# A change to a kernel

A Trainium2 kernel in Tile. Each change is traced through the code before it is run; then its result is given, and at the end why.

## The inputs

From the reference program:

~~~python
D_MODEL = 1024
BATCH = 1
SEQ = 1024
DEPTH = 1
CHUNK = 64
Q_BLOCK = 128
HEAD_DIM = 64
FOX_HEADS = 8
DSA_HEADS = 8
IDX_HEADS = 8
IDX_DIM = 32
TOPK_MAX = 256
ROPE_THETA = 500000.0
ROPE_FRACTION = 4
D_FF = 2816
N_SUBLAYERS = 3
NORM_EPS = 1e-6
FOX_WIDTH = FOX_HEADS * HEAD_DIM
DSA_WIDTH = DSA_HEADS * HEAD_DIM
IN_SIZES = (FOX_WIDTH, FOX_WIDTH, FOX_WIDTH, FOX_HEADS, DSA_WIDTH, HEAD_DIM, HEAD_DIM, IDX_HEADS * IDX_DIM, IDX_DIM, IDX_HEADS, D_MODEL, D_MODEL)
D_IN = sum(IN_SIZES)
kernel_name = 'hybrid_fox_dsa_macaron_block'
_drawn_inputs = setup_inputs
def setup_inputs(seed: int = 0) -> dict:
    key = jax.random.key(seed)
    ks = jax.random.split(key, 24)
    L = DEPTH
    def nrm(k, shape, fan_in, gain=1.0):
        return jax.random.normal(k, shape, jnp.float32) * (gain * fan_in ** -0.5)
    x = jax.random.normal(ks[0], (BATCH, SEQ, D_MODEL), jnp.float32)
    c = jax.random.normal(ks[1], (BATCH, D_MODEL), jnp.float32)
    offsets = jax.random.randint(ks[2], (BATCH, 1), 0, 1024) * CHUNK
    positions = (offsets + jnp.arange(SEQ, dtype=jnp.int32)[None, :]).astype(jnp.int32)
    ada_w = nrm(ks[3], (L, D_MODEL, 3 * N_SUBLAYERS * D_MODEL), D_MODEL, 0.5)
    ada_b = 0.02 * jax.random.normal(ks[4], (L, 3 * N_SUBLAYERS * D_MODEL), jnp.float32)
    norm_g = 1.0 + 0.05 * jax.random.normal(ks[5], (L, N_SUBLAYERS, D_MODEL), jnp.float32)
    ffn1_w1 = nrm(ks[6], (L, D_MODEL, D_FF), D_MODEL)
    ffn1_w3 = nrm(ks[7], (L, D_MODEL, D_FF), D_MODEL)
    ffn1_w2 = nrm(ks[8], (L, D_FF, D_MODEL), D_FF)
    w_in = nrm(ks[9], (L, D_MODEL, D_IN), D_MODEL)
    fox_f_bias = 2.0 + 0.1 * jax.random.normal(ks[10], (L, FOX_HEADS), jnp.float32)
    fox_qk_g = 1.0 + 0.05 * jax.random.normal(ks[11], (L, 2, HEAD_DIM), jnp.float32)
    dsa_qk_g = 1.0 + 0.05 * jax.random.normal(ks[12], (L, 2, HEAD_DIM), jnp.float32)
    w_br_fox = nrm(ks[13], (L, FOX_WIDTH, D_MODEL), FOX_WIDTH)
    w_br_dsa = nrm(ks[14], (L, DSA_WIDTH, D_MODEL), DSA_WIDTH)
    w_out = nrm(ks[15], (L, D_MODEL, D_MODEL), D_MODEL)
    ffn2_w1 = nrm(ks[16], (L, D_MODEL, D_FF), D_MODEL)
    ffn2_w3 = nrm(ks[17], (L, D_MODEL, D_FF), D_MODEL)
    ffn2_w2 = nrm(ks[18], (L, D_FF, D_MODEL), D_FF)
    return {'x': x, 'c': c, 'positions': positions, 'ada_w': ada_w, 'ada_b': ada_b,
            'norm_g': norm_g, 'ffn1_w1': ffn1_w1, 'ffn1_w3': ffn1_w3, 'ffn1_w2': ffn1_w2,
            'w_in': w_in, 'fox_f_bias': fox_f_bias, 'fox_qk_g': fox_qk_g, 'dsa_qk_g': dsa_qk_g,
            'w_br_fox': w_br_fox, 'w_br_dsa': w_br_dsa, 'w_out': w_out,
            'ffn2_w1': ffn2_w1, 'ffn2_w3': ffn2_w3, 'ffn2_w2': ffn2_w2}
def setup_inputs(seed=0):
    import zlib
    import numpy as np
    out = dict(_drawn_inputs(seed))
    spreads = {}
    factors = {'ada_b': 3.705, 'norm_g': 4.454, 'fox_f_bias': 64.0, 'fox_qk_g': 8.0, 'dsa_qk_g': 8.0}
    for name, (base, spread) in spreads.items():
        noise = np.random.default_rng([zlib.crc32(name.encode()), seed]).standard_normal(out[name].shape)
        drawn = base * np.exp(spread * noise) if base else spread * noise
        out[name] = jnp.asarray(drawn.astype(out[name].dtype))
    for name, factor in factors.items():
        out[name] = (out[name] * factor).astype(out[name].dtype)
    return out
~~~

## The kernel

This version passes the check below. Parts that the changes do not touch are left out, as marked.

~~~python
from contextlib import ExitStack
import numpy as np
import concourse.bass as bass
import concourse.tile as tile
from concourse import mybir
F32 = mybir.dt.float32
F32R = mybir.dt.float32r
BF16 = mybir.dt.bfloat16
U32 = mybir.dt.uint32
I32 = mybir.dt.int32
U16 = mybir.dt.uint16
AF = mybir.ActivationFunctionType
ALU = mybir.AluOpType
AX = mybir.AxisListType
PSUM = bass.MemoryType.PSUM
DRAM = bass.MemoryType.DRAM
D = 1024
T = 1024
FF = 2816
NF = FF // 128
H = 512
EPS = 1e-6
BIG = 1e30
# ... lines 24 to 31 left out
def split(k, hi, lo, src, act=True):
    nc = k.nc
    if act:
        nc.scalar.activation(hi, src, AF.Copy)
    else:
        nc.vector.tensor_copy(hi, src)
    nc.vector.tensor_sub(lo, src, hi.bitcast(F32))
def mm3(k, out, w_hi, w_lo, m_hi, m_lo, start, stop):
    mm = k.nc.tensor.matmul
    mm(out, w_hi, m_hi, start=start, stop=False)
    mm(out, w_hi, m_lo, start=False, stop=False)
    mm(out, w_lo, m_hi, start=False, stop=stop)
def rsqrt(k, y, v, pool, tag):
    nc = k.nc
    a = pool.tile(list(v.shape), F32, tag=tag, name=tag, bufs=2)
    nc.vector.tensor_scalar(a.bitcast(U32), v.bitcast(U32), 1, None, op0=ALU.logical_shift_right)
    nc.vector.tensor_scalar(y.bitcast(U32), a.bitcast(U32), -1.0, float(0x5F3759DF), op0=ALU.mult, op1=ALU.add)
    for _ in range(3):
# ... lines 50 to 79 stand in the diff
def norm_spread(k, r, ptile):
    rb = ptile()
    for b in range(4):
# ... lines 83 to 97 stand in the diff
            scaled(c + 1)
        t = u[c]
        nc.scalar.activation(t, t, AF.Identity, scale=k.A[:, s * 8 + c:s * 8 + c + 1],
                             bias=k.mod[:, 3 * s * 8 + c:3 * s * 8 + c + 1])
        a, b = k.h_tile(hf), k.h_tile(hf)
# ... lines 103 to 110 stand in the diff
        self.raws = [(p, n) for p, _, n in pools for _ in range(n)]
        self.i = self.j = 0
    def raw(self):
        p, n = self.raws[self.j % len(self.raws)]
        self.j += 1
        return p.tile([128, D], F32, tag="wr", name="wr", bufs=n)
    def pair(self):
        p, n = self.split[self.i % len(self.split)]
        self.i += 1
        return tuple(p.tile([128, D], F32R, tag=t, name=t, bufs=n) for t in ("wh", "wl"))
def load_w(k, src, n):
    nc = k.nc
    raw = k.w.raw()
    nc.sync.dma_start(raw[:, :n], src)
    hi, lo = k.w.pair()
    nc.scalar.activation(hi[:, :n], raw[:, :n], AF.Copy)
    k.lo_eng.tensor_sub(lo[:, :n], raw[:, :n], hi[:, :n].bitcast(F32))
    return hi, lo
def t512(k, dt=F32, name="t", home="c"):
    p, tag, n = k.homes[home]
    return p.tile([128, H], dt, tag=tag, name=name, bufs=n)
class Halves:
    def __init__(self, k, pool, halves, engines):
        self.k, self.pool, self.halves, self.engines, self.n = k, pool, halves, engines, 0
    def split(self, src):
        nc = self.k.nc
        hi, lo = (self.pool.tile([128, H], F32R, tag=t, name=t, bufs=self.halves) for t in ("wh", "wl"))
        nc.scalar.activation(hi, src, AF.Copy)
        self.engines[self.n % len(self.engines)].tensor_sub(lo, src, hi.bitcast(F32))
        self.n += 1
        return hi, lo
    def raw(self, src, i, home="c", name="wr"):
# ... lines 143 to 152 stand in the diff
def proj_t(k, ps, w, hf):
    hi, lo = w
    for c in range(8):
        cs = slice(c * 128, c * 128 + 128)
        mm3(k, ps, hi[:, cs], lo[:, cs], k.hh[hf][c], k.hl[hf][c], c == 0, c == 7)
        yield
def load_group(k, src, n):
    return [load_w(k, src[i], 2 * n) for i in range(4)]
# ... lines 161 to 168 stand in the diff
def sview(ps, w):
    n, m = chunks(w)
# ... lines 171 to 218 left out
    x1 = x[:, :, :, 0:half]
# ... lines 220 to 228 left out
NA = 432
O_IK, O_DK, O_DV, O_IW, O_FF = 256, 288, 352, 416, 424
def group_a(k, w, tk, dst, ptile):
    ps = ptile()
    proj_n(k, ps[:, :NA], w, NA, tk)
    k.nc.scalar.activation(dst, ps[:, :NA], AF.Copy)
# ... lines 235 to 238 left out
    nc.vector.tensor_reduce(v, sq, axis=AX.X, op=ALU.add)
# ... lines 240 to 253 left out
    sq = tmp.tile([128, T], F32, tag="ir", name="dksq", bufs=2)[:, 0:512]
# ... lines 255 to 280 left out
    for hf in range(2):
# ... lines 282 to 302 left out
    for hf in range(2):
# ... lines 304 to 307 left out
    for h0 in (0, 2, 4, 6):
# ... lines 309 to 343 left out
    f = lambda nm: tmp.tile([128, 6], F32, name="tk" + nm, bufs=1)
# ... lines 345 to 352 left out
        lo, hi = s16[:, :, 0], s16[:, :, 1]
        hs[qb], ls[qb] = (tmp.tile([128, n], U16, name=f"tk{x}{qb}") for x in "hl")
        a = tmp.tile([128, T], U16, tag="tka", name="tka", bufs=1)[:, :n]
        nc.vector.tensor_scalar(a, hi, 32768.0, 65535.0, op0=ALU.is_ge, op1=ALU.mult)
# ... lines 357 to 390 left out
    ku, kl, m = (tmp.tile([128, 6], U32, name="tk" + x, bufs=1) for x in ("ku", "kl", "m"))
# ... lines 392 to 403 left out
        e, y = (tmp.tile([128, T], BF16, tag="tk" + x, name="tk" + x, bufs=1)[:, :w] for x in "ey")
# ... lines 405 to 410 left out
        nc.vector.tensor_scalar(y, s, t, BIG, op0=ALU.is_lt, op1=ALU.mult)
# ... lines 412 to 417 left out
def group(k, src, n, ptile, wide, done, weight=1.9):
    if not wide:
        w = load_group(k, src, n)
        for tk in range(8):
# ... lines 422 to 427 left out
    ps = []
    for i in range(4):
        hi, lo = next(src)
        for tk in range(8):
# ... lines 432 to 443 left out
def squares(k, tmp, v, t, tk):
    sq = tmp.tile([128, 512], F32, tag="fsq", name="fsq", bufs=1)
    k.nc.scalar.activation(sq.rearrange("p (a b) -> p a b", a=2), t[:, tk - 1:tk + 1, 0:256], AF.Square)
    k.nc.vector.tensor_reduce(v[:, tk - 1:tk + 1, :], sq.rearrange("p (a b c) -> p a b c", a=2, b=4), axis=AX.X,
                              op=ALU.add)
def fox_group(k, p, tmp, src, pr, ptile, wide=False):
# ... lines 450 to 452 left out
    def done(tk, ps):
        nc.scalar.activation(t[:, tk, :], ps[:, :384], AF.Copy)
        if tk % 2:
            later(k, 1, lambda: squares(k, tmp, v, t, tk))
# ... lines 457 to 464 left out
    def done(tk, ps):
        nc.scalar.activation(t[:, tk, :], ps[:, :256], AF.Copy)
        if tk % 2:
            later(k, 1, lambda: squares(k, tmp, v, t, tk))
# ... lines 469 to 477 left out
def later(k, n, fn):
    k.tails.append((k.now + n, fn))
# ... lines 480 to 486 left out
    def __init__(self, k, parts, n):
        self.k, self.parts, self.q, self.n = k, list(parts), [], n
        self.fill(n)
# ... lines 490 to 497 left out
def gates(k, ws, hf, tmp, ptile, fine=1):
# ... lines 499 to 502 left out
        ps = ptile()
# ... lines 504 to 508 left out
        nc.scalar.activation(t, ps, AF.Tanh, scale=0.5)
        later(k, 2, lambda b=b, t=t: nc.sync.dma_start(k.d_gate[b, :, hf * H:hf * H + H], t))
# ... lines 511 to 522 left out
    for hf in range(2):
# ... lines 524 to 526 left out
        sl = slice(hf * H, hf * H + H)
# ... lines 528 to 543 left out
    for hf in range(2):
# ... lines 545 to 547 left out
        sl = slice(hf * H, hf * H + H)
# ... lines 549 to 569 left out
        ps = ps2()
# ... lines 571 to 581 left out
        nc.vector.tensor_tensor_reduce(pview(t, w), sview(ps, w), pview(hd.addend(qb), w), op0=ALU.add, op1=ALU.min,
                                       scale=1.0, scalar=3e38, accum_out=mn[:, 0:1])
# ... lines 584 to 591 left out
    py = ps_y()
# ... lines 593 to 602 left out
    last = None
# ... lines 604 to 621 left out
        last = (g, hi, lo)
# ... lines 623 to 629 left out
    t = k.ap0.tile([128, 8, 128], F32, tag="nat", name="nat", bufs=2)
# ... lines 631 to 668 left out
def attention(k, p, kind, npairs, out, ps2, ps_t, ps_y):
    pend = None
    yield from pair_heads(k, p, kind, 0, ps_t, out)
    for pr in range(npairs):
        heads = k.ready
        prep = pair_heads(k, p, kind, pr + 1, ps_t, out) if pr + 1 < npairs else iter(())
        for hi, hd in enumerate(heads):
            for j in range(4):
# ... lines 677 to 679 left out
                pend = (hd, j, hd.pr)
                if hi == 1:
                    for _ in range(2):
                        next(prep, None)
# ... lines 684 to 809 stand in the diff
    def pair(src, home="c"):
        a, b = t512(k, F32R, "h", home), t512(k, F32R, "h", home)
        split(k, a, b, src)
# ... lines 813 to 825 left out
    t3 = []
    def first(c):
        b12, b22, b11 = x[c][1], x[c + 4][1], x[c][0]
        t, t2 = t512(k, name="t3"), t512(k, name="t2")
        nc.vector.tensor_sub(t, b22, b12)
        t3.append(t)
        nc.vector.tensor_add(t2, b11, t)
        return pair(t2, "h1"), t2
    k.B["t2"], t2 = [], []
    def more(c):
        a, b = first(c)
        k.B["t2"].append(a)
        t2.append(b)
    for c in range(4):
        apply(c)
        apply(c + 4)
        if c:
            more(c - 1)
# ... lines 844 to 856 stand in the diff
    yield
OPERANDS = ("b11", "b21", "b22", "t1", "t2", "t3", "t4")
class UpPair:
    def __init__(self, k, i, w13, wq, bank, d_g):
# ... lines 861 to 874 stand in the diff
            sub(self.s2[m], self.a22[m], self.a21[m])
    def sum14(self, eng):
# ... lines 877 to 881 left out
        ps = self.bank()
# ... lines 883 to 886 left out
    def tile(self):
        return t512(self.k, name="z")
# ... lines 889 to 891 left out
    def steps(self):
# ... lines 893 to 911 left out
            result(m, "b11", plus(tile(), product(self.a12[m], "b21"), u[m]))
# ... lines 913 to 917 left out
            v[m] = plus(tile(), product(self.a21[m], "t3"), u[m])
# ... lines 919 to 921 left out
            result(m, "b22", plus(tile(), ps, v[m]))
# ... lines 923 to 927 left out
        for m in range(2):
            result(m, "b12", plus(u[m], product(self.a12[m], "b22"), u[m]))
            if m == 1:
                t = tile()
                nc.vector.tensor_sub(t, g["b22"], g["b12"])
# ... lines 933 to 935 left out
                t2 = tile()
                nc.vector.tensor_add(t2, g["b11"], t)
                store("t2", t2)
                t4 = tile()
                nc.vector.tensor_sub(t4, g["b21"], t2)
# ... lines 941 to 951 stand in the diff
            nc.sync.dma_start(d, t)
    for i, n in order:
        p = pairs[i]
        if n == (8 if i < 2 else 4):
            p.sum14(nc.vector if i < 2 else nc.gpsimd)
        if n == 5 and HEAD - 1 <= i < PAIRS - 1:
# ... lines 958 to 964 stand in the diff
            ahead()
        next(p.run)
        k.up_step += 1
# ... lines 968 to 983 stand in the diff
        i, half = (q, n[0] == "a" and n[1] == "2") if n[2] == "1" else (q + PAIRS, n[1] == "2")
        self.a[n][q] = self.wq.raw(self.w2[i], int(half), self.homes.pop(0), "a")
    def loads(self, upto):
        while self.loaded < min(upto, 7 * PAIRS):
            p, q = divmod(self.loaded, PAIRS)
            for n in (("a11",), ("a12", "a21"), ("a22",), (), (), (), ())[p]:
                self.load_a(n, q)
            t = self.g[p, q] = t512(self.k, name="g")
            self.k.nc.sync.dma_start(t, self.d_g[q, OPERANDS.index(self.ORDER[p][1])])
            for n, m in {0: [(q - 5, 0)] if q >= 5 else [], 2: [(q, 1)], 3: [(4 + q, 1), (4 + q, 0)]}.get(p, []):
                if n < (4 if p < 3 else 8):
                    t = self.x[n][m] = t512(self.k, name="xc")
                    self.x_in(t, n, m)
            self.loaded += 1
# ... lines 998 to 1000 left out
            nc.vector.tensor_sub(a["a11"], a["a11"], a["a21"])
        elif n == "s2":
            t = self.a["s2"][q] = t512(self.k, name="s2")
            nc.vector.tensor_sub(t, a["a22"], a["a11"])
        elif n == "s1":
            nc.vector.tensor_add(a["a21"], a["a21"], a["a22"])
        elif n == "s4":
            nc.vector.tensor_sub(a["a12"], a["a12"], a["s2"])
    def add(self, i, j, d, ps):
        k, db = self.k, 4 * i + d
        t = self.x[db][j]
        k.nc.vector.scalar_tensor_tensor(t, ps, k.G[:, self.s * 8 + db:self.s * 8 + db + 1], t, op0=ALU.mult, op1=ALU.add)
    def out(self, p, d, ps):
        u, add, done, nc = self.u, self.add, self.done, self.k.nc
# ... lines 1015 to 1024 left out
        elif p == 3:
            nc.vector.tensor_add(u[d], ps, u[d])
# ... lines 1027 to 1042 stand in the diff
            ops = []
            def mms(d, q):
                w, m = ops[q]
                c = slice(d * 128, d * 128 + 128)
# ... lines 1047 to 1052 stand in the diff
                w = self.wq.split(self.a[first][q])
                ops.append((w, self.wq.split(self.g.pop((p, q)))))
                if early not in (None, "s2"):
# ... lines 1056 to 1058 left out
                        mms(d, q)
            for d in range(4):
# ... lines 1061 to 1067 stand in the diff
        for pr in range(4):
            a = p.tile([128, T], F32R, tag="yw", name="yh", bufs=16)
            b = p.tile([128, T], F32R, tag="yw", name="yl", bufs=16)
            for hf in range(2):
                sl = slice(hf * H, hf * H + H)
                t = k.h_tile(hf, F32)
                nc.sync.dma_start(t, k.d_y[br][pr][:, sl])
                split(k, a[:, sl], b[:, sl], t)
# ... lines 1076 to 1082 stand in the diff
                for hf in range(2):
                    ps[br, i, hf] = q = pt1()
                    for kb in range(4):
                        sl = slice(hf * H, hf * H + H)
                        a, b = y[br * 4 + kb]
                        mm3(k, q, *part4(w[i], br * 4 + kb), a[:, sl], b[:, sl], kb == 0, kb == 3)
        for i in range(2):
# ... lines 1090 to 1096 stand in the diff
                nc.gpsimd.tensor_add(t[0], t[0], t[1])
                a, b = k.h_tile(hf), k.h_tile(hf)
                split(k, a, b, t[0])
                m[hf][d0 + i] = (a, b)
    return m
def mixer_out(k, m, x, wout, pt1, steps):
    nc = k.nc
    raws = []
# ... lines 1105 to 1111 left out
        hf, d2 = n // 8, n % 8
        w = [k.wq.split(t) for t in raws[n]]
        load(n + 3)
        ps = pt1()
        for db in range(8):
            mm3(k, ps, *part4(w, db), *m[hf][db], db == 0, db == 7)
        xs = x[d2][hf]
# ... lines 1119 to 1123 left out
    at = [0] * len(gens)
# ... lines 1125 to 1129 left out
    for g, _ in gens:
        for _ in g:
            pass
def beside(gen, n, main, total):
    done, sum_ = 0, 0.0
# ... lines 1135 to 1139 left out
    for _ in gen:
        pass
def at(main, gen, steps):
    for i, w in enumerate(main):
        if i in steps:
            next(gen, None)
        yield w
    for _ in gen:
        pass
# ... lines 1149 to 1156 left out
def chain(*gens):
    for g in gens:
        yield from g
def layer(tc, xT, c, pos, ada_w, ada_b, ng, inv, w13a, w2a, w_a, w_f, w_q, w_g, fb, fg, dg, wbr, wout, w13b, w2b, out):
    with ExitStack() as es:
        k = K()
        k.nc = nc = tc.nc
        def pool(stack, name, **kw):
            if kw.get("space") != DRAM:
                kw["reuse_waits"] = "tile"
            return stack.enter_context(tc.tile_pool(name=name, bufs=1, **kw))
        k.c = pool(es, "const")
        h1s = ExitStack()
        hp = [None, pool(h1s, "h1")]
        k.h_tile = lambda hf, dt=F32R: hp[hf].tile([128, H], dt, tag="h", name="h", bufs=16)
        dp = pool(es, "dram", space=DRAM)
        k.ada_w = ada_w
        cst = lambda shape, dt, nm: k.c.tile(shape, dt, name=nm)
        def const_in(shape, nm, src):
            t = cst(shape, F32, nm)
            nc.sync.dma_start(t, src)
            return t
# ... lines 1179 to 1181 left out
        k.ones_col = cst([128, 1], F32, "ones_col")
        nc.vector.memset(k.ones_col, 1.0)
        k.ident = cst([128, 128], F32, "ident")
        k.ident_r = cst([128, 128], F32R, "ident_r")
        k.ident_b = cst([128, 128], BF16, "ident_b")
        k.causal_b = cst([128, 128], BF16, "causal_b")
        k.mod = cst([128, 72], F32, "mod")
        k.A = cst([128, 24], F32, "A")
        k.G = cst([128, 24], F32, "G")
# ... lines 1191 to 1198 stand in the diff
        k.d_dkv = dram([128, 8, 128], "d_dkv")
        k.d_f = dram([8, T], "d_f")
        k.d_qkv = [dram([128, 8, 384], f"d_qkv{i}") for i in range(4)]
        k.d_dq = [dram([128, 8, 128], f"d_dq{i}") for i in range(4)]
# ... lines 1203 to 1258 stand in the diff
                nc.vector.tensor_scalar(k.g_dq, k.g_dq, -0.125, None, op0=ALU.mult)
                g2 = const_in([128, 2], "g2", fg)
                k.g_fk = g2[:, 1:2]
# ... lines 1262 to 1293 stand in the diff
        k.mask = {qb: sp.tile([128, (qb + 1) * 128], BF16, name=f"mk{qb}") for qb in range(2)}
        for qb in range(2):
# ... lines 1296 to 1298 left out
        with ExitStack() as ph:
            fp = pool(ph, "fox")
            ip = pool(ph, "idx")
            pp = pool(ph, "ps2", space=PSUM)
# ... lines 1303 to 1332 left out
        with ExitStack() as ph:
# ... lines 1334 to 1338 left out
            py = lambda: pp.tile([128, H], F32, tag="py", name="py", bufs=2)
# ... lines 1340 to 1347 left out
            def dsa():
# ... lines 1349 to 1352 left out
                yield from attention(k, ap, "dsa", 4, k.d_y[1], p2, pt, py)
            weave((chain(attention(k, ap, "fox", 4, k.d_y[0], p2, pt, py), dsa()), 300), (masks(k, mp), 40), (gates(k, ws, 1, ap, py), 144))
# ... lines 1355 to 1361 stand in the diff
            h1s.close()
            hp[1] = pool(ph, "h1b")
            hp[0] = pool(ph, "h0b")
# ... lines 1365 to 1378 stand in the diff
            def keep(j):
# ... lines 1380 to 1388 stand in the diff
                wq.engines = [nc.vector]
            more = lambda hf: next(ops[hf], None)
            mixer_out(k, m, x, wout, bank, {
# ... lines 1392 to 1405 stand in the diff
    w = np.stack([w1, w3]).reshape(2, 8, 128, NF, 128)
    return np.ascontiguousarray(w.transpose(3, 2, 0, 1, 4).reshape(NF, 128, 2, D))
# ... lines 1408 to 1441 left out
def kernel(**inputs):
# ... lines 1443 to 1446 left out
    for name, a in layout(**{n: np.asarray(v) for n, v in inputs.items()}).items():
        arrays[f"in_{name}"] = a
        args.append(nc.dram_tensor(f"in_{name}", a.shape, mybir.dt.from_np(a.dtype), kind="ExternalInput").ap())
    args.append(nc.dram_tensor("out_dram", (8, 128, T), F32, kind="ExternalOutput").ap())
# ... lines 1451 to 1455 left out
~~~

## The check

Each version is built for the chip and then run in the instruction-level simulator with its race detector on. The run must end, and the outputs must be finite and agree with the reference within bounds. A version can fail by a data race, a semaphore race, a deadlock, NaN or inf, wrong values, a read of memory that it has not written, or a refusal by the build. The simulator fills memory that was never written with NaN and refuses most reads of bytes that still belong to an earlier tile. Tile gives a tile its slot at its first write; tiles of one tag take their slots in the order in which the code first writes them, while other ready work may be reordered; a deadlock over slots is found when the kernel is built.

## Change 1, to the kernel above

~~~diff
--- before.py
+++ after.py
@@ -50,30 +50,28 @@
         nc.vector.scalar_tensor_tensor(a, y, -0.5, y, op0=ALU.mult, op1=ALU.mult)
         nc.vector.tensor_mul(a, a, v)
         nc.vector.scalar_tensor_tensor(y, a, 1.5, y, op0=ALU.add, op1=ALU.mult)
-def sq_tile(pool):
-    return lambda name: pool.tile([128, H], F32, tag=name, name=name, bufs=2)
-def norm_squares(k, hf, tile, x):
-    nc = k.nc
-    sl = slice(hf * H, hf * H + H)
-    acc = tile("nacc")
-    for c in range(8):
-        xs = x[c][hf] if isinstance(x[c], list) else x[c][:, sl]
-        if c == 0:
-            nc.scalar.activation(acc, xs, AF.Square)
-            continue
-        sq = tile("nsq")
-        nc.scalar.activation(sq, xs, AF.Square)
-        nc.gpsimd.tensor_add(acc, acc, sq)
-    return acc
-def norm_stats(k, acc, tmp, ptile):
-    return norm_spread(k, norm_rms(k, acc, tmp, ptile), ptile)
+class SquareSum:
+    def __init__(self, k):
+        self.k, self.acc = k, None
+    def add(self, x):
+        nc = self.k.nc
+        sq = t512(self.k, name="nsq" if self.acc else "nacc")
+        nc.scalar.activation(sq, x, AF.Square)
+        if self.acc:
+            nc.gpsimd.tensor_add(self.acc, self.acc, sq)
+        else:
+            self.acc = sq
 def norm_rms(k, acc, tmp, ptile):
     nc = k.nc
     ps = ptile()
     for b in range(4):
         nc.tensor.matmul(ps[:, b:b + 1], acc[:, b * 128:b * 128 + 128], k.ones_col, start=True, stop=True)
+    return norm_root(k, [ps[:, 0:4]], tmp)
+def norm_root(k, parts, tmp):
     v = tmp.tile([128, 4], F32, tag="nv", name="nv", bufs=2)
-    nc.vector.tensor_scalar(v, ps[:, 0:4], 1.0 / D, EPS, op0=ALU.mult, op1=ALU.add)
+    n = 4 // len(parts)
+    for i, t in enumerate(parts):
+        k.nc.vector.tensor_scalar(v[:, i * n:i * n + n], t, 1.0 / D, EPS, op0=ALU.mult, op1=ALU.add)
     r = tmp.tile([128, 4], F32, tag="nr", name="nr", bufs=2)
     rsqrt(k, r, v, tmp, "na")
     return r
@@ -83,15 +81,14 @@
         k.nc.tensor.matmul(rb[:, b * 128:b * 128 + 128], r[:, b:b + 1].to_broadcast([128, 128]), k.ident,
                            start=True, stop=True)
     return rb
-def norm_apply(k, s, hf, tmp, x, rb, cs=range(8)):
-    nc = k.nc
-    sl = slice(hf * H, hf * H + H)
+def norm_apply(k, s, hf, x, rb, cs=range(8)):
+    nc = k.nc
     if cs[0] == 0:
         k.hh[hf], k.hl[hf] = [], []
     u = {}
     def scaled(c):
-        u[c] = tmp.tile([128, H], F32, tag="nt", name="nt", bufs=3)
-        nc.vector.tensor_mul(u[c], x[c][:, sl], rb)
+        u[c] = t512(k, name="nt")
+        nc.vector.tensor_mul(u[c], x[c][hf], rb)
     scaled(cs[0])
     for c in cs:
         if c + 1 in cs:
@@ -103,8 +100,6 @@
         split(k, a, b, t)
         k.hh[hf].append(a)
         k.hl[hf].append(b)
-def norm(k, s, hf, tmp, x, ptile):
-    norm_apply(k, s, hf, tmp, x, norm_stats(k, norm_squares(k, hf, sq_tile(tmp), x), tmp, ptile))
 class Ring:
     def __init__(self, *pools):
         self.split = [(p, n) for p, n, _ in pools for _ in range(n)]
@@ -143,10 +138,6 @@
         t = t512(self.k, name=name, home=home)
         self.k.nc.sync.dma_start(t, src[:, i * H:i * H + H])
         return t
-    def load_wide(self, pool, bufs, src):
-        t = pool.tile([128, D], F32, tag="wr", name="wr", bufs=bufs)
-        self.k.nc.sync.dma_start(t, src)
-        return [self.split(t[:, i * H:i * H + H]) for i in range(2)]
 def part4(w, c):
     s = slice(c % 4 * 128, c % 4 * 128 + 128)
     return w[c // 4][0][:, s], w[c // 4][1][:, s]
@@ -161,8 +152,9 @@
 def proj_n(k, ps, w, n, tk):
     hf, o = tk // 4, (tk % 4) * 128
     for c in range(8):
-        hi, lo = w[c // 2]
-        cs = slice((c % 2) * n, (c % 2) * n + n)
+        hi, lo = w[c // 2] if len(w) == 4 else w[c]
+        j = c % 2 * n if len(w) == 4 else 0
+        cs = slice(j, j + n)
         mm3(k, ps, k.hh[hf][c][:, o:o + 128], k.hl[hf][c][:, o:o + 128], hi[:, cs], lo[:, cs], c == 0, c == 7)
 def chunks(w):
     return (1, w) if w <= 512 else (2, w // 2)
@@ -684,126 +676,37 @@
         for _ in prep:
             pass
     yield from att_values(k, p, *pend, ps_t, ps_y)
-def mod_sum(k, p, i, bufs=2):
-    nc = k.nc
-    acc = p.tile([128, D], F32, tag="macc", name="macc", bufs=bufs // 2)
+def mod_half(k, i, h, bank, ahead=2):
+    nc = k.nc
+    acc = t512(k, name="macc")
+    raws = []
     for kc in range(8):
-        raw = p.tile([128, D], F32, tag="mraw", name="mraw", bufs=bufs)
-        nc.sync.dma_start(raw, k.ada_w[kc * 128:(kc + 1) * 128, i * D:(i + 1) * D])
+        while len(raws) < min(8, kc + ahead):
+            t = t512(k, name="mraw")
+            n = len(raws)
+            nc.sync.dma_start(t, k.ada_w[n * 128:n * 128 + 128, i * D + h * H:i * D + h * H + H])
+            raws.append(t)
         c = k.cond[:, kc:kc + 1]
         if kc == 0:
-            nc.vector.tensor_scalar(acc, raw, c, None, op0=ALU.mult)
+            nc.vector.tensor_scalar(acc, raws[0], c, None, op0=ALU.mult)
         else:
-            nc.vector.scalar_tensor_tensor(acc, raw, c, acc, op0=ALU.mult, op1=ALU.add)
-        if kc % 4 == 3:
-            yield
-    k.acc[i] = acc
-def mod_cols(k, i, t, b0, n):
-    nc = k.nc
-    for b in range(b0, b0 + n):
-        nc.tensor.matmul(t[:, b:b + 1], k.acc[i][:, b * 128:(b + 1) * 128], k.ones_col, start=True, stop=True)
+            nc.vector.scalar_tensor_tensor(acc, raws[kc], c, acc, op0=ALU.mult, op1=ALU.add)
+        yield
+    t = bank()
+    for b in range(4):
+        nc.tensor.matmul(t[:, b:b + 1], acc[:, b * 128:b * 128 + 128], k.ones_col, start=True, stop=True)
+    mod_done(k, i, t, 4 * h, 4)
+    yield
 def mod_done(k, i, t, b0, n):
     nc = k.nc
     m = k.mod[:, i * 8 + b0:i * 8 + b0 + n]
-    nc.vector.tensor_add(m, t[:, b0:b0 + n], k.ada_b[:, i * 8 + b0:i * 8 + b0 + n])
+    nc.vector.tensor_add(m, t[:, 0:n], k.ada_b[:, i * 8 + b0:i * 8 + b0 + n])
     s, j = i // 3, i % 3
     c8 = slice(s * 8 + b0, s * 8 + b0 + n)
     if j == 1:
         nc.vector.scalar_tensor_tensor(k.A[:, c8], m, 1.0, k.ng[:, c8], op0=ALU.add, op1=ALU.mult)
     elif j == 2:
         nc.vector.tensor_scalar(k.G[:, c8], m, 0.5, None, op0=ALU.mult)
-def mod_vec(k, p, i, ps):
-    yield from mod_sum(k, p, i)
-    t = ps()
-    mod_cols(k, i, t, 0, 8)
-    mod_done(k, i, t, 0, 8)
-    yield
-def ffn(k, s, x, w13, w2, p, ps_a, ps_o, extra, done, first=None, last=False):
-    nc = k.nc
-    tiles = {0: first} if first else {}
-    def up(fb, hf):
-        if fb not in tiles:
-            tiles[fb] = (load_w(k, w13[fb, :, 0], D), load_w(k, w13[fb, :, 1], D))
-        w1, w3 = tiles[fb]
-        pa = ps_a()
-        list(proj_t(k, pa, w1, hf))
-        pb = ps_a()
-        list(proj_t(k, pb, w3, hf))
-        si = p.tile([128, H], F32, tag="si", name="si", bufs=2)
-        nc.scalar.activation(si, pa, AF.Silu)
-        nc.vector.tensor_mul(si, si, pb)
-        gh = p.tile([128, H], F32R, tag="gh", name="gh", bufs=6)
-        gl = p.tile([128, H], F32R, tag="gl", name="gl", bufs=6)
-        split(k, gh, gl, si)
-        return gh, gl
-    def part(w, db):
-        t = w if len(w) == 1 else w[db // 4:db // 4 + 1]
-        o = db * 128 if len(w) == 1 else db % 4 * 128
-        return t[0][:, o:o + 128]
-    def down(grp, order):
-        for db, hf in order:
-            po = ps_o()
-            for j, (g, w) in enumerate(grp):
-                mm3(k, po, part(w[0], db), part(w[1], db), *g[hf], j == 0, j == len(grp) - 1)
-            xs = x[db][:, hf * H:hf * H + H]
-            nc.vector.scalar_tensor_tensor(xs, po, k.G[:, s * 8 + db:s * 8 + db + 1], xs, op0=ALU.mult, op1=ALU.add)
-    one = lambda w: ([w[0]], [w[1]])
-    def spare(i, src):
-        raw = k.w.raw()
-        nc.sync.dma_start(raw, src)
-        big = lambda tag, bufs: [p.tile([128, D], F32R, tag=tag, name="ws", bufs=bufs)]
-        if i == 0:
-            hi, lo = big("mraw", 2), big("mraw", 2)
-        else:
-            hi = big("macc", 1)
-            lo = [p.tile([128, H], F32R, tag="gl", name="ws", bufs=6) for _ in range(2)]
-        nc.scalar.activation(hi[0], raw, AF.Copy)
-        for n, t in enumerate(lo):
-            c = slice(n * D // len(lo), (n + 1) * D // len(lo))
-            nc.vector.tensor_sub(t, raw[:, c], hi[0][:, c].bitcast(F32))
-        return hi, lo
-    both = [(db, h) for db in range(8) for h in range(2)]
-    pend = None
-    for f0 in range(0, NF - 2, 2):
-        g = {}
-        order = [(0, 0), (1, 0), (0, 1), (1, 1)] if f0 == 0 else [(0, 0), (0, 1), (1, 0), (1, 1)]
-        grp = []
-        for n, (i, hf) in enumerate(order):
-            g[i, hf] = up(f0 + i, hf)
-            if n == 1 and pend:
-                down(pend, both)
-                pend = None
-            if hf == 1:
-                grp.append(((g[i, 0], g[i, 1]), one(load_w(k, w2[f0 + i], D))))
-            next(extra, None)
-        pend = grp
-    w = [None, None]
-    if last:
-        g = {}
-        for i in range(2):
-            for hf in range(2):
-                g[i, hf] = up(NF - 2 + i, hf)
-            w[i] = one(load_w(k, w2[NF - 2 + i], D))
-            if pend:
-                down(pend, both)
-                pend = None
-        for hf in range(2):
-            down([((g[i, 0], g[i, 1]), w[i]) for i in range(2)], [(db, hf) for db in range(8)])
-            done(hf)
-        return
-    for hf in range(2):
-        grp = []
-        for i in range(2):
-            fb = NF - 2 + i
-            tiles[fb] = (load_w(k, w13[fb, :, 0], D), load_w(k, w13[fb, :, 1], D))
-            gi = up(fb, hf)
-            if pend:
-                down(pend, both)
-                pend = None
-            w[i] = w[i] or spare(i, w2[fb])
-            grp.append(((gi, gi), w[i]))
-        down(grp, [(db, hf) for db in range(8)])
-        done(hf)
 PAIRS = NF // 2
 def operands(k, s, hf, x, rb):
     nc = k.nc
@@ -844,13 +747,13 @@
     more(3)
     yield
     k.B["t3"] = [pair(t, "h1") for t in t3]
+    for c in range(4):
+        nc.vector.tensor_sub(x[c + 4][0], x[c + 4][0], t2[c])
     yield
     for c in range(4):
-        nc.gpsimd.tensor_sub(x[c][1], x[c][1], x[c][0])
+        nc.vector.tensor_sub(x[c][1], x[c][1], x[c][0])
     k.B["t1"] = [pair(x[c][1]) for c in range(4)]
     yield
-    for c in range(4):
-        nc.vector.tensor_sub(x[c + 4][0], x[c + 4][0], t2[c])
     k.B["t4"] = [pair(x[c + 4][0]) for c in range(4)]
     yield
     k.B["b22"] = [pair(x[c + 4][1]) for c in range(4)]
@@ -861,14 +764,15 @@
         self.k, self.i, self.w13, self.wq, self.bank, self.d_g = k, i, w13, wq, bank, d_g
         self.a11, self.a21, self.a12, self.a22, self.s2 = ([None, None] for _ in range(5))
         self.run = self.steps()
-    def load1(self, home="g"):
+    def load1(self, home="g", halves=(0, 1)):
         for m in range(2):
-            self.a11[m], self.a12[m] = (self.wq.raw(self.w13[self.i, :, m], h, home) for h in range(2))
+            for h in halves:
+                (self.a11, self.a12)[h][m] = self.wq.raw(self.w13[self.i, :, m], h, home)
     def load2(self):
         for m in range(2):
             self.a21[m], self.a22[m] = (self.wq.raw(self.w13[self.i + PAIRS, :, m], h) for h in range(2))
-    def sum32(self):
-        sub = self.k.nc.gpsimd.tensor_sub
+    def sum32(self, eng):
+        sub = eng.tensor_sub
         for m in range(2):
             sub(self.a21[m], self.a11[m], self.a21[m])
             self.s2[m] = t512(self.k, name="s2")
@@ -941,11 +845,10 @@
                 store("t4", t4)
             yield
 HEAD = 3
-def up_all(k, pairs, steps, ahead):
+def up_all(k, pairs, order, steps, ahead, extra=None):
     nc = k.nc
     k.stores, k.up_step = [], 0
-    order = [(i, n) for i in range(HEAD) for n in range(4)] + [(i, n) for i in range(HEAD) for n in range(4, 14)] + \
-        [(i, n) for i in range(HEAD, PAIRS) for n in range(14)]
+    order = order + [(i, n) for i in range(HEAD) for n in range(4, 14)] + [(i, n) for i in range(HEAD, PAIRS) for n in range(14)]
     def stores(last):
         while k.stores and (last or k.stores[0][0] <= k.up_step):
             _, d, t = k.stores.pop(0)
@@ -958,7 +861,7 @@
             pairs[i + 1].load1()
         if n == 9 and i < PAIRS - 1:
             pairs[i + 1].load2()
-            pairs[i + 1].sum32()
+            pairs[i + 1].sum32(nc.gpsimd)
         if (i, n) == (1, 4):
             p.wq.engines = [nc.vector, nc.gpsimd]
         if (i, n) == (PAIRS - 1, 8):
@@ -968,16 +871,20 @@
         stores(False)
         for f in steps.get(k.up_step, ()):
             f()
+        if extra and n >= 4:
+            next(extra, None)
+    for _ in extra or ():
+        pass
     stores(True)
 class Down:
-    ORDER = (("a11", "b11", None), ("a12", "b21", "s3"), ("s2", "t2", "s2"), ("a11", "t3", "s1"), ("a21", "t1", "s4"),
-             ("a12", "b22", None), ("a22", "t4", None))
+    ORDER = (("a11", "b11", None), ("a12", "b21", "s3"), ("s2", "t2", "s2"), ("a11", "t3", "s1"), ("a22", "t4", "s4"),
+             ("a21", "t1", None), ("a12", "b22", None))
     LEAD = 6
-    def __init__(self, k, s, w2, wq, bank, d_g, x_in, done):
+    def __init__(self, k, s, w2, wq, bank, d_g, homes, x_in, done):
         self.k, self.s, self.w2, self.wq, self.bank, self.d_g, self.done = k, s, w2, wq, bank, d_g, done
         self.a = {n: [None] * PAIRS for n in ("a11", "a12", "a21", "a22", "s2")}
         self.g, self.u, self.loaded = {}, {}, 0
-        self.homes = ["h0"] * 16 + ["h1"] * 16 + ["g"] * 8 + ["c"] * 4
+        self.homes = list(homes)
         self.x = [[None] * 2 for _ in range(8)]
         self.x_in = x_in
     def load_a(self, n, q):
@@ -1027,16 +934,16 @@
             add(1, 1, d, u[d])
             add(1, 0, d, u[d])
         elif p == 4:
+            add(1, 0, d, ps)
+            done(self.x[4 + d][0], 4 + d, 0)
+        elif p == 5:
             add(0, 1, d, ps)
             add(1, 1, d, ps)
             done(self.x[4 + d][1], 4 + d, 1)
-        elif p == 5:
+        else:
             add(0, 1, d, ps)
             done(self.x[d][1], d, 1)
-        else:
-            add(1, 0, d, ps)
-            done(self.x[4 + d][0], 4 + d, 0)
-    def run(self):
+    def run(self, steps={}):
         k = self.k
         for p, (first, _, early) in enumerate(self.ORDER):
             ps = [self.bank() for _ in range(4)]
@@ -1047,6 +954,8 @@
                 mm3(k, ps[d], w[0][:, c], w[1][:, c], *m, q == 0, q == PAIRS - 1)
             together = PAIRS - 3 if p == 6 else PAIRS
             for q in range(PAIRS):
+                for f in steps.get((p, q), ()):
+                    f()
                 self.loads(p * PAIRS + q + 1 + self.LEAD)
                 if early == "s2":
                     self.sum("s2", q)
@@ -1061,7 +970,7 @@
                 for q in range(together, PAIRS):
                     mms(d, q)
                 self.out(p, d, ps[d])
-def branches(k, p, raws, gates, wbr, pt1):
+def branches(k, p, wbr, pt1):
     nc = k.nc
     y = []
     for br in range(2):
@@ -1076,7 +985,8 @@
             y.append((a, b))
     m = [[None] * 8, [None] * 8]
     for d0 in range(0, 8, 2):
-        w = [k.wq.load_wide(raws, 6, wbr[d0 + i]) for i in range(2)]
+        raws = [[k.wq.raw(wbr[d0 + i], j, "g") for j in range(2)] for i in range(2)]
+        w = [[k.wq.split(t) for t in r] for r in raws]
         ps = {}
         for br in range(2):
             for i in range(2):
@@ -1090,7 +1000,7 @@
             for hf in range(2):
                 t = []
                 for br in range(2):
-                    g = gates()
+                    g = p.tile([128, H], F32, tag="gr", name="gr", bufs=8)
                     nc.sync.dma_start(g, k.d_gate[br * 8 + d0 + i, :, hf * H:hf * H + H])
                     nc.vector.scalar_tensor_tensor(g, g, 1.0, ps[br, i, hf], op0=ALU.add, op1=ALU.mult)
                     t.append(g)
@@ -1191,8 +1101,7 @@
         k.hh, k.hl = [None] * 2, [None] * 2
         k.pz_i = 0
         k.tails, k.now = [], 0
-        k.lo_eng = nc.vector
-        k.acc = {}
+        k.lo_eng = nc.gpsimd
         dram = lambda shape, nm: dp.tile(shape, F32, name=nm)
         d_x = dram([8, 128, T], "d_x")
         k.d_na = dram([4, 128, NA], "d_na")
@@ -1203,56 +1112,66 @@
         k.d_gate = dram([16, 128, T], "d_gate")
         k.d_y = [[dram([128, T], f"d_y{b}{i}") for i in range(4)] for b in range(2)]
         s1, s2 = ExitStack(), ExitStack()
-        w2 = pool(s2, "w2", side="right")
         hp[0] = pool(s1, "h0", side="right")
-        k.w = Ring((pool(s1, "w1", side="right"), 3, 1), (w2, 2, 2))
+        d_g = [dram([PAIRS, 7, 128, H], f"d_g{i}") for i in range(2)]
         with ExitStack() as ph:
-            xp = pool(ph, "x1")
-            nt = pool(ph, "n1")
+            k.wq = wq = Halves(k, pool(ph, "w0", side="right"), 8, [nc.vector, nc.gpsimd])
+            rp = pool(ph, "rms0", side="right")
+            k.homes = {"h0": (hp[0], "h", 16), "h1": (hp[1], "h", 16), "c": (pool(ph, "common0"), "t", 52)}
+            k.homes["g"] = k.homes["c"]
             pp = pool(ph, "ps1", space=PSUM)
-            ps_a = lambda: pp.tile([128, H], F32, tag="a", name="a", bufs=4)
-            ps_o = lambda: pp.tile([128, H], F32, tag="o", name="o", bufs=4)
-            x = [xp.tile([128, T], F32, name=f"x{i}") for i in range(8)]
-            def load_x(hf):
+            bank = lambda: pp.tile([128, H], F32, tag="b", name="b", bufs=8)
+            on, cm = (t512(k, name="on")[:, 0:128] for _ in range(2))
+            nc.gpsimd.memset(on, 1.0)
+            nc.gpsimd.affine_select(k.ident, on, pattern=[[-1, 128]], compare_op=ALU.is_equal, fill=0.0, base=0,
+                                    channel_multiplier=1)
+            nc.vector.tensor_copy(k.ident_r, k.ident)
+            nc.vector.tensor_copy(k.ident_b, k.ident)
+            nc.gpsimd.memset(cm, 0.0)
+            nc.gpsimd.affine_select(cm, cm, pattern=[[-1, 128]], compare_op=ALU.is_ge, fill=BIG, base=0,
+                                    channel_multiplier=1)
+            nc.vector.tensor_copy(k.causal_b, cm)
+            x = [[None] * 2 for _ in range(8)]
+            rms, ops = [None, None], [None, None]
+            def load_x(t, i, j):
+                nc.sync.dma_start(t, xT[i, :, j * H:j * H + H])
+            def squares(j):
+                ps = [bank() for _ in range(4)]
                 for i in range(8):
-                    nc.sync.dma_start(x[i][:, hf * H:hf * H + H], xT[i, :, hf * H:hf * H + H])
-            with tc.tile_pool(name="setup", bufs=1) as st:
-                on = st.tile([128, 128], F32, name="on")
-                nc.gpsimd.memset(on, 1.0)
-                nc.gpsimd.affine_select(k.ident, on, pattern=[[-1, 128]], compare_op=ALU.is_equal, fill=0.0, base=0,
-                                        channel_multiplier=1)
-                nc.vector.tensor_copy(k.ident_r, k.ident)
-                nc.vector.tensor_copy(k.ident_b, k.ident)
-                cm = st.tile([128, 128], F32, name="cm")
-                nc.gpsimd.memset(cm, 0.0)
-                nc.gpsimd.affine_select(cm, cm, pattern=[[-1, 128]], compare_op=ALU.is_ge, fill=BIG, base=0,
-                                        channel_multiplier=1)
-                nc.vector.tensor_copy(k.causal_b, cm)
-            with ExitStack() as early, tc.manual_schedule():
-                ep = pool(early, "early")
-                load_x(0)
-                k.ada_b = const_in([128, 72], "ada_b", ada_b)
-                k.ng = const_in([128, 24], "ng", ng)
-                sq = norm_squares(k, 0, sq_tile(nt), x)
-                w0 = (load_w(k, w13a[0, :, 0], D), load_w(k, w13a[0, :, 1], D))
-                list(mod_sum(k, ep, 0, 6))
-                t = [ps_a(), ps_a(), ps_a()]
-                rb = norm_stats(k, sq, nt, ps_o)
-                mod_cols(k, 0, t[0], 0, 8)
-                list(mod_sum(k, ep, 1, 6))
-                load_x(1)
-                mod_done(k, 0, t[0], 0, 8)
-                for i, b0 in enumerate((0, 4)):
-                    mod_cols(k, 1, t[1 + i], b0, 4)
-                mod_done(k, 1, t[1], 0, 4)
-                norm_apply(k, 0, 0, nt, x, rb, range(4))
-                mod_done(k, 1, t[2], 4, 4)
-                sq = norm_squares(k, 1, sq_tile(nt), x)
-                norm_apply(k, 0, 0, nt, x, rb, range(4, 8))
-                norm_apply(k, 0, 1, nt, x, norm_stats(k, sq, nt, ps_o))
-            p = pool(ph, "f1")
+                    sq = t512(k, name="nsq")
+                    nc.scalar.activation(sq, x[i][j], AF.Square)
+                    for b in range(4):
+                        nc.tensor.matmul(ps[b][:, 0:1], sq[:, b * 128:b * 128 + 128], k.ones_col, start=i == 0, stop=i == 7)
+                rms[j] = norm_root(k, [t[:, 0:1] for t in ps], rp)
+            def start_x(j):
+                for i in range(8):
+                    x[i][j] = t512(k, name="x")
+                    load_x(x[i][j], i, j)
+            def spread(j):
+                ops[j] = operands(k, 0, j, x, norm_spread(k, rms[j], bank))
+            more = lambda j: next(ops[j], None)
+            pairs = [UpPair(k, i, w13a, wq, bank, d_g[0]) for i in range(PAIRS)]
+            start_x(0)
+            k.ada_b = const_in([128, 72], "ada_b", ada_b)
+            k.ng = const_in([128, 24], "ng", ng)
+            squares(0)
+            for i in (1, 0):
+                list(mod_half(k, i, 0, bank, 8))
+            spread(0)
+            more(0)
+            for i in range(HEAD):
+                pairs[i].load1("c", (0,))
+            def second():
+                for i in (1, 0):
+                    list(mod_half(k, i, 1, bank, 8))
+                more(0)
+                for i in range(HEAD):
+                    pairs[i].load1("c", (1,))
+                start_x(1)
+                pairs[0].load2()
             def later():
-                yield from mod_vec(k, p, 2, ps_o)
+                yield from mod_half(k, 2, 0, bank)
+                yield from mod_half(k, 2, 1, bank)
                 k.fbias = const_in([128, 8], "fbias", fb[None, :].to_broadcast([128, 8]))
                 k.g_dk = const_in([128, 64], "g_dk", dg[1:2, :].to_broadcast([128, 64]))
                 k.g_dq = const_in([128, 64], "g_dq", dg[0:1, :].to_broadcast([128, 64]))
@@ -1262,32 +1181,52 @@
                 nc.vector.tensor_scalar(g2[:, 0:1], g2[:, 0:1], -0.125, None, op0=ALU.mult)
                 k.g_fq = g2[:, 0:1]
                 it = const_in([128, 12], "inv", inv)
+                yield
                 with tc.tile_pool(name="rt", bufs=1) as st:
                     rope_tables(k, pos, st, it)
-                for i in range(3, 9):
-                    yield from mod_vec(k, p, i, ps_o)
-            def done(hf):
-                sl = slice(hf * H, hf * H + H)
-                for i in range(8):
-                    nc.sync.dma_start(d_x[i, :, sl], x[i][:, sl])
-                if hf == 0:
-                    norm(k, 1, 0, nt, x, ps_o)
-                    return
-                k.wa = load_group(k, w_a, NA)
-                sq = norm_squares(k, 1, sq_tile(nt), x)
-                def first(tk):
-                    t = p.tile([128, H], F32, tag="gh", name="nat", bufs=6)
-                    group_a(k, k.wa, tk, t[:, :NA], ps_a)
-                    nc.sync.dma_start(k.d_na[tk], t[:, :NA])
-                first(0)
-                first(1)
-                rb = norm_stats(k, sq, nt, ps_o)
-                first(2)
-                first(3)
-                norm_apply(k, 1, 1, nt, x, rb)
-            ex = later()
-            ffn(k, 0, x, w13a, w2a, p, ps_a, ps_o, ex, done, first=w0)
-        k.lo_eng = nc.gpsimd
+                for i in range(3, 8):
+                    for h in range(2):
+                        yield from mod_half(k, i, h, bank)
+            next1 = lambda: more(1)
+            sq = [SquareSum(k), SquareSum(k)]
+            wa = []
+            def done(t, i, j):
+                nc.sync.dma_start(d_x[i, :, j * H:j * H + H], t)
+                sq[j].add(t)
+            def stats(j):
+                rms[j] = norm_rms(k, sq[j].acc, rp, bank)
+            def h0(cs):
+                if cs[0] == 0:
+                    rms[0] = norm_spread(k, rms[0], bank)
+                norm_apply(k, 1, 0, down.x, rms[0], cs)
+            def load_wa(c):
+                t = t512(k, name="war")[:, 0:NA]
+                nc.sync.dma_start(t, w_a[c // 2][:, c % 2 * NA:c % 2 * NA + NA])
+                hi, lo = (t512(k, F32R, "wa")[:, 0:NA] for _ in range(2))
+                split(k, hi, lo, t)
+                wa.append((hi, lo))
+            down = Down(k, 0, w2a, wq, bank, d_g[0], ["h0"] * 11 + ["h1"] * 16 + ["c"] * 6 + ["h0"] * 5 + ["c"] * 6, load_x, done)
+            up_all(k, pairs, [(i, n) for m in (0, 2) for i in range(HEAD) for n in (m, m + 1)],
+                   {6: [second, lambda: squares(1)], 8: [lambda: spread(1)], 9: [next1], 10: [lambda: pairs[0].sum32(nc.vector)], 12: [next1], 16: [next1],
+                    18: [next1], 20: [next1]}, lambda: down.loads(down.LEAD), later())
+            wq.engines = [nc.vector]
+            steps = {(5, 1): [lambda: stats(0)], (5, 4): [lambda: h0(range(4))], (5, 7): [lambda: h0(range(4, 8))]}
+            steps.update({(6, c): [lambda c=c: load_wa(c)] for c in range(8)})
+            down.run(steps)
+            def first(tk):
+                t = t512(k, name="nat")
+                group_a(k, wa, tk, t[:, :NA], bank)
+                nc.sync.dma_start(k.d_na[tk], t[:, :NA])
+            first(0)
+            first(1)
+            stats(1)
+            first(2)
+            rb = norm_spread(k, rms[1], bank)
+            first(3)
+            norm_apply(k, 1, 1, down.x, rb)
+        w2 = pool(s2, "w2")
+        k.w = Ring((pool(s1, "w1", side="right"), 3, 1), (w2, 2, 2))
+        k.wa = load_group(k, w_a, NA)
         s3 = ExitStack()
         sp = pool(s3, "s")
         k.s = {qb: sp.tile([128, (qb + 1) * 128], F32, name=f"s{qb}") for qb in range(2, 8)}
@@ -1355,7 +1294,6 @@
         s3.close()
         s2.close()
         d_x2 = dram([8, 2, 128, H], "d_x2")
-        d_g = dram([PAIRS, 7, 128, H], "d_g")
         pp = pool(es, "ps5", space=PSUM)
         bank = lambda: pp.tile([128, H], F32, tag="b", name="b", bufs=8)
         with ExitStack() as ph:
@@ -1365,14 +1303,14 @@
             gp = pool(ph, "g", side="right")
             k.wq = wq = Halves(k, pool(ph, "w3", side="right"), 8, [nc.vector, nc.gpsimd])
             rp = pool(ph, "rms", side="right")
-            k.homes = {"h0": (hp[0], "h", 16), "h1": (hp[1], "h", 16), "g": (gp, "g", 8)}
+            k.homes = {"h0": (hp[0], "h", 16), "h1": (hp[1], "h", 16), "g": (gp, "g", 12)}
             with ExitStack() as ph2:
-                m = branches(k, pool(ph2, "br"), pool(ph2, "w3r", side="right"), lambda: t512(k, name="gr", home="g"), wbr, bank)
-            k.homes["c"] = (pool(ph, "common", side="right"), "t", 45)
+                m = branches(k, pool(ph2, "br"), wbr, bank)
+            k.homes["c"] = (pool(ph, "common", side="right"), "t", 41)
             x = [[t512(k, name="xb") for _ in range(2)] for _ in range(8)]
-            sq, rms = [None, None], [None, None]
+            sq, rms = [SquareSum(k), SquareSum(k)], [None, None]
             ops = [None, None]
-            pairs = [UpPair(k, i, w13b, wq, bank, d_g) for i in range(PAIRS)]
+            pairs = [UpPair(k, i, w13b, wq, bank, d_g[1]) for i in range(PAIRS)]
             def load_x(j):
                 for i in range(8):
                     nc.sync.dma_start(x[i][j], d_x[i, :, j * H:j * H + H])
@@ -1380,9 +1318,10 @@
                 for i in range(8):
                     nc.sync.dma_start(d_x2[i, j], x[i][j])
             def squares(hf):
-                sq[hf] = norm_squares(k, hf, lambda name: t512(k, name=name), x)
+                for i in range(8):
+                    sq[hf].add(x[i][hf])
             def stats(hf):
-                rms[hf] = norm_rms(k, sq[hf], rp, bank)
+                rms[hf] = norm_rms(k, sq[hf].acc, rp, bank)
             def spread(hf):
                 ops[hf] = operands(k, 2, hf, x, norm_spread(k, rms[hf], bank))
             def of_dve():
@@ -1392,14 +1331,16 @@
                 0: [lambda: load_x(0)], 3: [lambda: load_x(1)], 8: [lambda: squares(0)], 9: [lambda: stats(0)],
                 10: [lambda: keep(0), lambda: spread(0)],
                 11: [lambda: more(0), pairs[0].load1], 12: [lambda: more(0), pairs[0].load2],
-                13: [pairs[1].load1, pairs[0].sum32], 14: [lambda: pairs[2].load1("c"), of_dve]})
+                13: [pairs[1].load1, lambda: pairs[0].sum32(nc.gpsimd)], 14: [lambda: pairs[2].load1("c"), of_dve]})
             keep(1)
             squares(1)
             next1 = lambda: more(1)
-            down = Down(k, 2, w2b, wq, bank, d_g, lambda t, i, j: nc.sync.dma_start(t, d_x2[i, j]),
+            down = Down(k, 2, w2b, wq, bank, d_g[1], ["h0"] * 16 + ["h1"] * 16 + ["g"] * 12, lambda t, i, j: nc.sync.dma_start(t, d_x2[i, j]),
                         lambda t, i, j: nc.sync.dma_start(out[i, :, j * H:j * H + H], t))
-            up_all(k, pairs, {1: [lambda: stats(1)], 3: [lambda: spread(1)], 4: [next1], 12: [next1],
-                              14: [next1], 16: [next1], 18: [next1]}, lambda: down.loads(down.LEAD))
+            last = chain(mod_half(k, 8, 0, bank), mod_half(k, 8, 1, bank))
+            up_all(k, pairs, [(i, n) for i in range(HEAD) for n in range(4)],
+                   {1: [lambda: stats(1)], 3: [lambda: spread(1)], 4: [next1], 12: [next1], 14: [next1], 16: [next1],
+                    18: [next1]}, lambda: down.loads(down.LEAD), at(iter([None] * 40), last, range(20, 40)))
             wq.engines = [nc.vector]
             down.run()
 def _up(w1, w3):
~~~

### Trace

1. Hunks in order.
 - The norm helpers become `SquareSum` (tag "t") and `norm_root`.
 - `norm_apply` reads `x[c][hf]` and takes `nt` from `t512`.
 - `load_wide` goes. `proj_n` accepts 8 weight pairs.
 - `mod_half` replaces `mod_sum`/`mod_vec`; `ffn` goes.
 - `operands` moves the `t2` subtraction earlier. `load1` takes halves and `sum32` an engine.
 - `up_all` takes `order` and `extra`.
 - `Down.ORDER`, `out`, `homes` and `steps` change.
 - `branches` takes raws from "g" (12) and gates from tag "gr" (8).
 - In `layer`, FFN 1 uses the pair scheme, with 52 "t" slots and 8 PSUM banks. `w2` moves left and `d_g` becomes two tensors.
 - Phase 5 has g 12 and c 41, and adaLN vector 8 is computed there.

2. Are the adaLN columns ready when read? `mod_half(k, i, 0, ...)` writes columns `4*h..4*h+3`, so h=0 gives blocks 0 to 3. The order `(1, 0)` fills `k.A` and `k.mod` for those blocks before `spread(0); more(0)`. `second` makes h=1 and then calls `more(0)`. In `mod_done`, `t[:, 0:n]` matches matmuls to `t[:, b:b+1]`, b=0..3. Each has start and stop True; a start clears the bank's bits but not its data, so the four columns survive. Raw counts with ahead=8 at kc=0: eight loads, then `raws[0..7]`. With ahead=2: two loads at kc=0, one more per trip, and `raws[7]` exists at kc=6. Indexing holds.

3. Do all nine vectors appear? 0 and 1 come at the start. Then 2, and `range(3, 8)`, in `later`; 8 comes in phase 5. Each half yields 9 times, so `later` has 18+1+90=109 yields against 11*10=110 steps with n>=4, and the rest is drained. In phase 5, `at` starts at item 20 and drains after 40; two halves need 18 of its 20 steps, so `k.G` for s=2 is written before `down.run`. Vector 2 is complete before the first `Down`.

4. Order in the first `up_all`. Steps 1 to 6 are (0,0),(0,1),(1,0),(1,1),(2,0),(2,1). These have a11 from `load1("c", (0,))` and the first segment of operands. `second` at step 6 brings the second segment, a12, x half 1 and pair 0's a21/a22. `squares(1)` comes after `start_x(1)` in the same list. Step 8 is (0,3), where `spread(1)` reads `rms[1]`, already set. Step 10 runs `pairs[0].sum32(nc.vector)`, after both a11 and a21 are loaded and before (0,4) at step 13. The inner lines of `steps` are left out; the split by n=0,1 and n=2,3 fits the two calls.

5. Squares by matmul: four banks, column 0 only, `start=i == 0`, `stop=i == 7`. Could one group clear another's bits? Each b has its own bank, so the zero regions are disjoint. `norm_root` with four parts gives n=1 and writes `v[:, i:i+1]`; with one part n=4. All four columns are filled, each operand has one PSUM input.

6. Moved subtraction in `operands`: `x[c + 4][0] -= t2[c]` now precedes t1. The t1 lines read only `x[c][1]` and `x[c][0]`, and `first` has read its blocks already. t3 reads `t3` tiles. The values are the same, and four t2 tiles are freed sooner. `t1` on Vector instead of GpSimd is legal SBUF arithmetic.

7. `Down.ORDER` with in-place sums. s3: a11 -= a21 during p1. s2 = a22 - a11 in p2. s1: a21 += a22 in p3. s4: a12 -= s2 in p4. Now p4 multiplies a22 by t4: is a22 still plain? Nothing writes it. p5 uses a21 = s1 with t1, p6 uses a12 = s4 with b22. The `out` branches moved alongside: p4 adds to (1,0), p5 to (0,1) and (1,1), p6 to (0,1). (4+d,0) has both u (p3) and p4 before `done`; (4+d,1) closes at p5, (d,1) at p6. The table and the branches agree.

8. Homes: 11 a11 in h0, 22 a12/a21 in 16 h1 + 6 c, 11 a22 in 5 h0 + 6 c. Sum 44, as popped. h0 holds 16. Can `h0(range(4))` at (5,4) obtain h slots? a11 died at p3 and a22 at p4, so all 16 are free. Half 1 tiles in h1 come after p6, when a12 is dead.

9. "t" slots in the first `Down`, worst near the end of p2: 12 A tiles, 16 x, 11 s2, 4 u, 7 g, 1 accumulator = 51 of 52. The half-0 `nsq` tiles of blocks 0 to 3 belong to an earlier product. In p4 the a22 and s2 tiles drain before the other half-0 squares. In p6: 16 wa, 8 x, remaining a12 and g, 1 accumulator, all well below 52. It fits, narrowly.

10. "t" slots in the first `up_all`. Exact liveness depends on left-out lines. Phase 5 had c 45 + g 8 = 53; with t2 released early c 41 serves, and pair 2 still goes to "c", so g still needs 8 in this stretch, 49 in all. FFN 1 adds `macc` and two `mraw` from n=4 on: 3, giving 52. The count matches the constant, though it is an estimate. While `second` makes its adaLN halves at step 6, "t" holds 8 x, 6 a11, up to 9 adaLN tiles and a few results: far below.

11. Phase 5 `Down`: 12 x, 11 s2, 4 u, 7 g = 34 of 41, with the 44 A tiles in 16+16+12. No over-subscription.

12. Space. FFN 1: h0 32, h1 32, split 32, common 104 KiB = 200, plus constants and the short "rt" pool. Phase 5: 64+24+32+82 = 202, the same as 64+16+32+90. During `branches`: the pool was 64+24 with g 16, now 80 with g 24; equal totals. The "rt" size is left out, so the first total cannot be closed to the byte; it starts 2 KiB below phase 5.

13. Pool order. The left side holds const, h1, w2, s; `s3.close()` then `s2.close()` then `h1s.close()` is last-in first-out. On the right, h0 lies below w0 and rms0, which `ph` closes before w1 opens. "rt" opens and closes between two yields.

14. `proj_n` with 8 pairs takes `w[c]`, columns 0..431, and `load_wa` loads `w_a[c // 2]` at `c % 2 * NA`. Groups tk 0..3 read `k.hh[0]`, filled by two `h0` calls, with the list reset only at `cs[0] == 0`. `k.wa` is reloaded through the ring's five pairs afterwards for other code.

15. PSUM turnover: p5 takes 4 banks, `stats(0)` one, `h0` one held to (5,7); p6's four follow. The spread bank's last reader is a Vector multiply issued by (5,7), before p6 asks. `branches` uses 4 of 8 split pairs per trip and 4 of 12 g raws; 8 gates fit "gr".

16. Names: `later` and `squares` in `layer` are local and hide module names only there; `Down` captured the earlier `load_x` object, whose signature `(t, i, j)` fits `self.x_in(t, n, m)`. x is reread from xT, so operands' in-place changes do no harm.

17. Weighing: no certain fault was met. The riskiest point is slot pressure in tag "t" during the first `up_all` with `extra` running; `"t", 52` closes it as 49 + 3. Next is the h0 reuse at (5,4), closed by the new position of a22 at p4. The forecast is a pass, with deadlock over slots as the main alternative.

Verdict before the run: it passes the check (chance of passing: 80 in 100).

### Result

The version deadlocked.

~~~text
DeadlockException: Deadlock detected!
Tile a_19835 (needed by I-19836, InstDMACopy from kernel.py::139) is waiting for a slot of tag 'h' of pool 'h0b' (bufs=16); all of that tag's slots are held by h_16092, h_16093, h_16098, h_16099, h_16104, h_16105, h_16110, h_16111, h_16162, h_16163, h_16168, h_16169, h_16174, h_16175, h_16180, h_16181.
Tile a_20176 (needed by I-20177, InstDMACopy from kernel.py::139) is waiting for a slot of tag 'h' of pool 'h1b' (bufs=16); all of that tag's slots are held by h_16500, h_16501, h_16512, h_16513, h_16524, h_16525, h_16532, h_16533, h_16694, h_16695, h_16698, h_16699, h_16702, h_16703, h_16706, h_16707.
Tile wr_18228 (needed by I-18229, InstDMACopy from kernel.py::139) is waiting for a slot of tag 'g' of pool 'g' (bufs=12); all of that tag's slots are held by wr_17237, wr_17239, wr_17241, wr_17243, wr_17585, wr_17587, wr_17589, wr_17591, wr_17918, wr_17920, wr_17922, wr_17924.
Tile s2_17098 (needed by I-17099, InstTensorTensor from kernel.py::779) is waiting for a slot of tag 't' of pool 'common' (bufs=41); all of that tag's slots are held by h_16754, h_16755, h_16758, h_16759, h_16762, h_16763, h_16766, h_16767, h_16809, h_16810, h_16813, h_16814, h_16817, h_16818, h_16821, h_16822, h_16885, h_16886, h_16889, h_16890, h_16893, h_16894, h_16897, h_16898, wr_16278, wr_16280, wr_16282, wr_16284, wr_17089, wr_17091, wr_17093, wr_17095, z_16536, z_16555, z_16595, z_16615, z_16634, z_16674, z_17022, z_17045, z_17085.
If the tiles on a line above must be live at the same time, raise bufs= for their tag or give some of them another tag.
  line 1392, in kernel: with tile.TileContext(nc) as tc:
~~~

## Trying a fix

The deciding line is that of tag "t" in "common": 41 slots hold 24 operand tiles, 8 raw weights and 9 z, and s2_17098 of `sum32` needs one more. The raws wr_17089 to wr_17095 are a `load2`; wr_16278 to wr_16284 are likely `pairs[2].load1("c")`. The change cut "t" from 45 to 41 and raised "g" from 8 to 12, but left that call in "c". Before, the same 41 tiles left 4 slots free. "g" would hold the raws of pairs 0, 1 and 2, 4 each, exactly 12; pair 3 loads at (2, 5), after pair 0. A repair can give "t" back four places. Moving pair 2 to the default home "g" does so without more SBUF; raising "t" would leave four "g" slots idle. The waits on h0b, h1b and g concern later loads.

~~~diff
--- before.py
+++ after.py
@@ -1332,5 +1332,5 @@
                 10: [lambda: keep(0), lambda: spread(0)],
                 11: [lambda: more(0), pairs[0].load1], 12: [lambda: more(0), pairs[0].load2],
-                13: [pairs[1].load1, lambda: pairs[0].sum32(nc.gpsimd)], 14: [lambda: pairs[2].load1("c"), of_dve]})
+                13: [pairs[1].load1, lambda: pairs[0].sum32(nc.gpsimd)], 14: [pairs[2].load1, of_dve]})
             keep(1)
             squares(1)
~~~

At the stuck point "t" now holds 37 of 41, the same four spare slots as before the change, and space totals do not move. Vector 8 adds one `macc` and two `mraw` only from pair 2 on, when the three waiting z of pair 2 have become its working tiles. Phase 5 `Down` needs 34. The remaining risk is a count over left-out lines, or a race or wrong value that the failed build hid; a pass is more likely. Chance of passing: 80 in 100.

The patched version passed the check.

The run confirms that moving pair 2's early first raws to "g" removes the shortage with 41 and 12 slots; the patched version was not run on a chip. The patch cures the fault for the check and gives up no part of the change; the only order it adds is that of slots in "g", where the first raws of pair 3 now wait for slots of earlier pairs. What the forecast says of the three waiting z of pair 2 guesses at left-out lines; the run shows only that the slots suffice. Raising "t" to 45 was no other place with "g" at 12: phase 5 would take 210 KiB, more than the about 208 KiB there is. It would not have left four "g" slots idle, as the forecast says: the message shows all 12 held with pair 2 still in "c", since the first raws of later pairs take them.

## Why change 1 failed

The rule that decides is that a tile which needs a slot waits until a tile of its own tag lets one go; free slots in another pool do not help it. Before the change, "t" had 45 slots, and `load1("c")` was how pair 2's early raws got past a "g" of 8, which two pairs fill. The enlarged "g" removed the reason for that argument, and the smaller "t" removed the room for it.

On a chip. The build stops while the instructions are being ordered, so no program exists and nothing reaches a chip.

The trace in hindsight. Step 10 went wrong. It quoted the earlier 45 + 8, said that "with t2 released early c 41 serves", and saw that pair 2 "still goes to "c"". It never counted the 41. Its "49 in all" merely adds 41 and 8, and the remaining estimate serves FFN 1, where `k.homes["g"] = k.homes["c"]` makes one shared pool of 52. Phase 5 has two separate pools, and its "g" has 12 slots, not 8.

The printed pair `"g", 12` and `"t", 41` beside the unchanged `load1("c")` showed four slots moved without their user. Step 10 also left out that phase 5 now runs `mod_half(k, 8, ...)` on "t", an `macc` and up to two `mraw`; the patched version has that too, and passes. Step 11 counted only `Down`. Step 12 compared bytes, which cannot show slot pressure. Step 17 closed the slot risk with `"t", 52`, the wrong phase. It named slot deadlock as the main alternative, but placed the riskiest point in FFN 1.

To carry over. When a change moves slots from one tag to another and keeps their sum, check that each tile the move was meant for now names the new home, and count each pool's peak in the phase that uses it.
